# A change to a kernel

A Trainium2 kernel in raw Bass. Each change is traced through the code before it is run; then its result is given, and at the end why.

## The inputs

From the reference program:

~~~python
D_MODEL = 1024
BATCH = 1
SEQ = 256
DEPTH = 4
N_MIXERS = 3
N_LAYERS_A = (DEPTH + 2) // 3
N_LAYERS_B = (DEPTH + 1) // 3
N_LAYERS_C = DEPTH // 3
A_HEADS = 8
A_DK = 128
A_DV = 128
A_QK_W = A_HEADS * A_DK
A_V_W = A_HEADS * A_DV
A_CONV = 4
A_CHUNK = 64
A_IN_W = 2 * A_QK_W + 2 * A_V_W + 2 * A_HEADS
B_DH = 64
B_HEADS = D_MODEL // (2 * B_DH)
B_BLOCK = 128
REL_BUCKETS = 32
REL_MAX_DIST = 128
C_CHUNK = 128
C_HALF = 2 * D_MODEL
C_GROUPS = 8
C_GW = C_HALF // C_GROUPS
N_EXPERTS = 16
N_GROUPS = 4
EXPERTS_PER_GROUP = N_EXPERTS // N_GROUPS
TOP_K = 2
D_EXPERT = 512
DN_ALPHA = (2 * DEPTH) ** 0.25
DN_BETA = (8 * DEPTH) ** -0.25
EPS = 1e-5
kernel_name = "hybrid_deltanet_diffattn_gmlp_groupmoe"
_drawn_inputs = setup_inputs
def setup_inputs(seed: int = 0) -> dict:
    key = jax.random.key(seed)
    ks = iter(jax.random.split(key, 40))
    f32 = jnp.float32
    def nrm(shape, scale):
        return jax.random.normal(next(ks), shape, f32) * scale
    def gain(shape):
        return 1.0 + nrm(shape, 0.02)
    nA, nB, nC = N_LAYERS_A, N_LAYERS_B, N_LAYERS_C
    a_decay = jax.random.uniform(next(ks), (nA, A_HEADS), f32, 1.0, 16.0)
    dt = jnp.exp(jax.random.uniform(next(ks), (nA, A_HEADS), f32, math.log(1e-3), math.log(1e-1)))
    return {
        "x": nrm((BATCH, SEQ, D_MODEL), 1.0),
        "ln_mix_g": gain((DEPTH, D_MODEL)),
        "ln_mix_b": nrm((DEPTH, D_MODEL), 0.02),
        "ln_ffn_g": gain((DEPTH, D_MODEL)),
        "ln_ffn_b": nrm((DEPTH, D_MODEL), 0.02),
        "a_w_in": nrm((nA, D_MODEL, A_IN_W), D_MODEL ** -0.5),
        "a_conv": nrm((nA, A_CONV, 2 * A_QK_W + A_V_W), A_CONV ** -0.5),
        "a_a_log": jnp.log(a_decay),
        "a_dt_bias": dt + jnp.log(-jnp.expm1(-dt)),
        "a_norm_g": gain((nA, A_DV)),
        "a_w_out": nrm((nA, A_V_W, D_MODEL), A_V_W ** -0.5 * DN_BETA),
        "b_w_in": nrm((nB, D_MODEL, 3 * D_MODEL), D_MODEL ** -0.5),
        "b_lambda": nrm((nB, 4, B_DH), 0.1),
        "b_norm_g": gain((nB, 2 * B_DH)),
        "b_w_out": nrm((nB, D_MODEL, D_MODEL), D_MODEL ** -0.5 * DN_BETA),
        "rel_bias": nrm((REL_BUCKETS, B_HEADS), 0.2),
        "c_w_in": nrm((nC, D_MODEL, 2 * C_HALF), D_MODEL ** -0.5),
        "c_ln_g": gain((nC, C_HALF)),
        "c_ln_b": nrm((nC, C_HALF), 0.02),
        "c_w_s": nrm((nC, C_GROUPS, C_CHUNK, C_CHUNK), C_CHUNK ** -0.5),
        "c_b_s": gain((nC, C_GROUPS, C_CHUNK)),
        "c_w_out": nrm((nC, C_HALF, D_MODEL), C_HALF ** -0.5 * DN_BETA),
        "w_router": nrm((D_MODEL, N_EXPERTS), D_MODEL ** -0.5),
        "router_bias": nrm((N_EXPERTS,), 0.01),
        "e_w1": nrm((DEPTH, N_EXPERTS, D_MODEL, D_EXPERT), D_MODEL ** -0.5),
        "e_w3": nrm((DEPTH, N_EXPERTS, D_MODEL, D_EXPERT), D_MODEL ** -0.5),
        "e_w2": nrm((DEPTH, N_EXPERTS, D_EXPERT, D_MODEL), D_EXPERT ** -0.5 * DN_BETA),
    }
def setup_inputs(seed=0):
    import zlib
    import numpy as np
    out = dict(_drawn_inputs(seed))
    spreads = {}
    factors = {'a_norm_g': 2.977, 'b_norm_g': 3.091, 'c_ln_g': 21.365, 'c_ln_b': 46.419, 'c_b_s': 14.085}
    for name, (base, spread) in spreads.items():
        noise = np.random.default_rng([zlib.crc32(name.encode()), seed]).standard_normal(out[name].shape)
        drawn = base * np.exp(spread * noise) if base else spread * noise
        out[name] = __import__('jax').numpy.asarray(drawn.astype(out[name].dtype))
    for name, factor in factors.items():
        out[name] = (out[name] * factor).astype(out[name].dtype)
    return out
~~~

## The kernel

This version passes the check below. Parts that the changes do not touch are left out, as marked.

~~~python
import math
from contextlib import ExitStack
import concourse.bass as bass
from concourse import mybir
F32 = mybir.dt.float32
ACT = mybir.ActivationFunctionType
ALU = mybir.AluOpType
AX = mybir.AxisListType.X
P = 128
D = 1024
SEQ = 256
TT = SEQ // P
KC = D // P
# ... lines 14 to 16 left out
E = 16
GROUPS = 4
# ... lines 19 to 26 left out
CAP = 64
# ... lines 28 to 31 left out
XC = 2 * SEQ + CAP
# ... lines 33 to 35 left out
C_ID, C_NEG, C_LV, C_IDC, C_CUM, C_BLK, C_TRI, C_CD = 0, 128, 192, 576, 640, 768, 896, 1024
# ... lines 37 to 41 left out
C_CHUNK = C_SLOT + Q
C_SB = C_CHUNK + 2 * SEQ // CAP
# ... lines 44 to 62 left out
        for tt in range(TT):
# ... lines 64 to 73 left out
    for i, kind in enumerate(kinds):
# ... lines 75 to 175 left out
def place_units(units):
# ... lines 177 to 184 left out
    for src, last in units:
# ... lines 186 to 192 left out
        for slot, after in free + [(EARLY, None), (LATE, None)]:
            put((i,) + waiting.pop(0), None, slot, after)
        free = []
        for p in range(E // 2):
            for step, part in enumerate(((0, 1), (2, 3), None, (4,), (5,))):
# ... lines 198 to 201 left out
                for slot, after in freed:
                    if waiting:
                        put((i,) + waiting.pop(0), None, slot, after)
# ... lines 205 to 207 left out
def trunk(nc, w, out, kinds=ALL_KINDS, with_moe=True):
# ... lines 209 to 211 left out
    with ExitStack() as ctx:
        def sb(name, shape):
            return ctx.enter_context(nc.sbuf_tensor(name, shape, F32))
        def sem(name):
            return ctx.enter_context(nc.semaphore(name))
        ring = [sb(f"ring{s}", [P, 8, 512]) for s in range(SLOTS)]
        early_slot = sb("early_slot", [P, UNIT])
        H = sb("H", [P, TT, D])
        HT = sb("HT", [P, KC, SEQ])
        gB = sb("gB", [P, D])
        bB = sb("bB", [P, D])
        K_ = sb("consts_sb", [P, C_SB])
        ident = K_[:, C_ID:C_ID + P]
# ... lines 225 to 231 left out
        chunk_base = K_[:, C_CHUNK:C_SB]
        onehot = bB[0:REL_BUCKETS + 1, 0:TOEP]
        work = sb("work", [P, 18432])
        pieces = [[r[:, :, :].rearrange("p a b -> p (a b)")] for r in ring]
        pieces += [[early_slot[:, :]], [work[:, 14336:18432]], [work[:, 0:2048], HT[:, :, :].rearrange("p a b -> p (a b)")]]
# ... lines 237 to 239 left out
        mixrows = work[0:2 * DEPTH, 17408:18432]
# ... lines 241 to 256 left out
        epsc = sb("epsc", [P, 2])
        warm = sb("warm", [P, 1])
        stats = sb("stats", [P, TT, 24])
        mv = sb("mv", [P, TT, 2])
        rs = sb("rs", [P, 4, TT])
# ... lines 262 to 267 stand in the diff
        abr = sb("abr", [P, 8, TT, HEADS])
        gsc = sb("gsc", [P, 8, TT, HEADS])
        egl = sb("egl", [P, TT, HEADS, 2])
        ssq = sb("ssq", [P, 4, TT, HEADS])
        lm = sb("lm", [P, 8])
        sm = sb("sm", [P, HEADS, 8])
        def view(lo, a, b):
            return work[:, lo:lo + a * b].rearrange("p (a b) -> p a b", a=a)
        NW = [view(0, HEADS, CHUNK), view(2560, HEADS, CHUNK)]
        qT, kT, vT = view(512, HEADS, SEQ), view(3072, HEADS, SEQ), view(5120, HEADS, SEQ)
        gate = view(7168, TT, D)
        Ktok, Vtok = [view(9216 + 2048 * n, HEADS, P) for n in range(TT)], [view(10240 + 2048 * n, HEADS, P) for n in range(TT)]
        DT, AT = [view(13312 + 512 * n, HEADS, CHUNK) for n in range(TT)], [view(14336 + 512 * n, HEADS, CHUNK) for n in range(TT)]
        EGB, S = view(15360, HEADS, P), view(16384, HEADS, P)
        XT = [view(17408 + 512 * n, HEADS, CHUNK) for n in range(TT)]
        X, Y, *AM = [HT[:, 2 * n:2 * n + 2, :].rearrange("p a (b c) -> p (a b) c", c=CHUNK) for n in range(4)]
        Tig = Y
        kd = [EGB, Ktok[0]]
        cv = [work[:, 9216 + 256 * n:9472 + 256 * n] for n in range(4)]
        sq = [work[:, 10240 + 512 * n:10752 + 512 * n] for n in range(2)]
        lnr = [work[:, 11264 + 512 * n:11776 + 512 * n] for n in range(2)]
# ... lines 289 to 303 left out
        TB = work[:, 8192:8192 + HEADS * TOEP].rearrange("p (h k) -> p h k", h=HEADS)
        TBr = work[:, 15360:18432]
        flip = work[:, 15104:15232]
        L = [work[:, 11264 + 768 * n:11264 + 768 * n + 768].rearrange("p (m k) -> p m k", m=2) for n in range(2)]
        PA = [work[:, 12800 + 384 * n:12800 + 384 * n + 384] for n in range(2)]
        PT = [work[:, 13568 + 384 * n:13568 + 384 * n + 384] for n in range(2)]
        bO = view(14336, HEADS, SEQ)
        Vb = view(6144, TT, D)
# ... lines 312 to 314 left out
        gC, bC = work[:, 8192:10240], work[:, 10240:12288]
# ... lines 316 to 318 left out
        logitT = work[:, 6144:6144 + SEQ]
        selb = work[:, 2304:2560]
        iota2 = K_[:, C_IOTA:C_IOTA + 2 * CAP]
        XH = view(0, TT, D)
        rt = view(8192, 8, TT * E)
        rg = view(8448, 8, TT * GROUPS)
        pairs = work[:, 8704:9216]
        sel, selgT = view(2048, TT, 2 * CAP), work[:, 2560:2816]
        x_ = view(2816, KC, 2 * CAP)
        sil = [work[:, 3840:4352], work[:, 6784:7296]]
        h_ = [work[:, 4352:4864], work[:, 7296:7808]]
        hT = [view(4864, 4, CAP), view(7808, 4, CAP)]
        y_ = work[:, 5120:6144]
        m_sel, m_x = view(6144, TT, Q), view(6208, KC, Q)
        m_place = view(6464, TT, PASSES * (E + 2))
        m_sil, m_turned = [work[:, 8704 + 512 * n:9216 + 512 * n] for n in range(2)]
# ... lines 335 to 342 stand in the diff
        slot_in = [sem(f"slot_in{s}") for s in range(SLOTS + 3)]
        params_in = sem("params_in")
        masks_in = sem("masks_in")
        ident_in = sem("ident_in")
# ... lines 347 to 355 left out
        var_ready = sem("var_ready")
        rstd_ready = sem("rstd_ready")
        xhat_ready = sem("xhat_ready")
        h_ready = sem("h_ready")
# ... lines 360 to 365 stand in the diff
        x_moved = sem("x_moved")
        baton = sem("baton")
        weights_read = sem("weights_read")
        tap_ready = sem("tap_ready")
# ... lines 370 to 403 left out
        v_chain = sem("v_chain")
        a_chain = sem("a_chain")
        p_chain = sem("p_chain")
        class Chain:
            def __init__(self, eng, s):
                self.eng, self.s, self.n = eng, s, 0
            def then(self, ins):
                ins.then_inc(self.s, 1)
                self.n += 1
            def wait(self):
                self.eng.wait_ge(self.s, self.n)
            def link(self, ins):
                self.then(ins)
                self.wait()
        def wait_data(eng, *key):
            b, n = at[key]
            eng.wait_ge(filled[b], n + 1)
            return bank[b]
        def wait_copy(eng, *key):
            b, n = at[key]
            eng.wait_ge(drained[b], n + 1)
        def reads(j, tt, c, hg):
# ... lines 426 to 431 stand in the diff
        @block.sync
        def _(sp):
            def load(s, src):
                sp.dma_start(ring[s][:, :, :], src).then_inc(slot_in[s], 16)
            def load_expert(s, i, p, q):
# ... lines 437 to 439 left out
                src = w[name][i, e].rearrange("(p m) n -> p m n", p=P)
                share = n // len(pieces[s])
                for c, piece in enumerate(pieces[s]):
                    sp.dma_start(piece.rearrange("p (m n) -> p m n", m=share), src[:, c * share:(c + 1) * share, :]).then_inc(slot_in[s], 16)
            def release(last):
                if last[0] == "moe":
                    _, i, p, step = last
                    if (p, step) == (E // 2 - 1, STEPS):
                        sp.wait_ge(filled[4], at[("moe", i)][4] + E // 2)
                    else:
                        sp.wait_ge(weights_read, p * STEPS + ((STEPS * (E // 2) - 1) * i + step))
                elif last[0] == "gathered":
                    b, n = at[("cg", last[1], KC - 1)]
                    sp.wait_ge(filled[b], n + 1)
                    sp.wait_ge(h_ready, 4 * last[1] + 4)
                else:
                    b, n = at[last]
# ... lines 457 to 465 stand in the diff
                    b, n = at["y", key[0], TT - 1, 1]
                    sp.wait_ge(filled[b], n + 1)
                if src is None:
                    load_expert(slot, *key)
                elif key == 0:
                    for c in range(4):
                        cs = slice(c * P, (c + 1) * P)
                        sp.dma_start(ring[slot][:, :, cs], src[:, :, cs]).then_inc(first_in[c], 16)
                else:
                    load(slot, src)
            for tt in range(TT):
                sp.wait_ge(h_ready, 2 * (2 * n_layers - (0 if with_moe else n_layers)) + tt + 1)
                sp.dma_start(out[0, tt * P:(tt + 1) * P, :], H[:, tt, :]).then_inc(out_done, 16)
            sp.wait_ge(out_done, 16 * TT)
# ... lines 480 to 485 left out
        def bcast(src, n):
            return bass.AP(tensor=src.tensor, offset=src.offset, ap=[[0, P], [1, n]])
        @block.gpsimd
        def _(pool):
# ... lines 490 to 500 left out
            def residual(phase, which, i):
                nonlocal ph
                ph += 1
                pool.wait_ge(rows_in, 32 * ph)
                if phase == last_phase:
                    return
# ... lines 507 to 512 stand in the diff
                if not which:
                    for k in range(KC):
                        wait_data(pool, "ht", phase, k)
                else:
                    pool.wait_ge(xhat_ready, 6 * i + 4)
                for tt in range(TT):
                    if which:
                        own.then(pool.tensor_tensor(H[:, tt, :].rearrange("t (p k) -> t k p", k=KC), XH[:, tt, :].rearrange("t (k p) -> t k p", k=KC),
                                                    gB[:, :].rearrange("t (p k) -> t k p", k=KC), ALU.mult))
                    else:
                        own.then(pool.tensor_tensor(H[:, tt, :], H[:, tt, :], gB[:, :], ALU.mult))
                own.wait()
                for tt in range(TT):
                    pool.tensor_tensor(H[:, tt, :], H[:, tt, :], bB[:, :], ALU.add).then_inc(h_ready, 1)
            def delta(i, j):
                for n in range(8):
                    src = (qT if n < 4 else kT)[:, 2 * (n % 4):2 * (n % 4) + 2, :]
# ... lines 530 to 532 left out
                    pool.tensor_tensor(sq[n % 2].rearrange("p (a b) -> p a b", a=2), src, src, ALU.mult).then_inc(squares, 1)
# ... lines 534 to 539 left out
                def gate_gain(tt, nh):
                    wait_copy(pool, "gate", i, tt, nh)
                    gt = gate[:, tt, nh * 512:(nh + 1) * 512].rearrange("p (h d) -> p h d", d=P)
                    pool.tensor_tensor(gt, gt, angb[:, j, :].unsqueeze(1).to_broadcast([P, 4, P]), ALU.mult).then_inc(gate_ready, 1)
                def mask(tt, lv):
                    for hg in range(2):
# ... lines 546 to 549 left out
                        pool.tensor_tensor(half(AM[lv % 2], hg), half(AT[tt], hg),
                                           level(lv).unsqueeze(1).to_broadcast([P, 4, CHUNK]), ALU.mult).then_inc(masked, 1)
# ... lines 552 to 584 left out
        def _(act):
            own = Chain(act, a_chain)
            a = nc.scalar.activation
            act.dma_start(ident, w["consts"][:, C_ID:C_ID + P]).then_inc(ident_in, 16)
# ... lines 589 to 595 left out
            for dst, src in rows:
                act.dma_start(dst, src).then_inc(rows_for_cols, 16)
# ... lines 598 to 609 left out
            for dst, src in small:
                act.dma_start(dst, src).then_inc(params_in, 16)
# ... lines 612 to 638 left out
            def delta(i, j, nn):
# ... lines 640 to 652 left out
                def silu(c):
                    wait_copy(act, "conv", i, c)
                    dst = (qT, kT)[c // 8][:, c % 8, :]
                    a(dst, cv[c % 4], ACT.Silu).then_inc(silu_qkv, 1)
                def tap(c):
                    ps = wait_data(act, "conv", i, c)
                    if c < 16:
                        if c >= 4:
                            act.wait_ge(silu_qkv, 18 * j + c - 3)
                        dst = cv[c % 4]
                    else:
                        dst = vT[:, c - 16, :]
                    a(dst, ps[:, 0:SEQ], ACT.Copy, scale=convcols[:, j, 72 + c:73 + c]).then_inc(tap_ready, 1)
# ... lines 666 to 748 left out
                def scale_state(tt, c):
                    before = (0, 0) if c else (0, 1)
                    for hg in range(2):
                        act.wait_ge(state_read, reads(j, tt, c, hg))
                        wait_copy(act, "su", i, *before, hg)
# ... lines 754 to 787 left out
            def gmlp(i, j):
# ... lines 789 to 793 left out
                for u in (4, 5, 6, 7, 0, 1, 2, 3):
                    for tt in range(TT):
                        ps = wait_data(act, "z", i, u, tt)
                        dst = v_[:, tt, (u - 4) * 512:(u - 3) * 512] if u >= 4 else u_[:, tt, u * 512:(u + 1) * 512]
# ... lines 798 to 803 left out
            def rows_load(phase, which, i):
# ... lines 805 to 812 left out
                act.dma_start(gB[:, :], bcast(w[g][i], D)).then_inc(rows_in, 16)
                act.dma_start(bB[:, :], bcast(w[b][i], D)).then_inc(rows_in, 16)
            def toeplitz():
                act.wait_ge(rel_out, 16)
                act.dma_start(flip, w["consts"][:, C_FLIP:C_ALL]).then_inc(toep_in, 16)
                for lo, n, off in ((0, P, P), (P, SEQ, 0)):
                    act.dma_start(TBr.rearrange("p (h k) -> p h k", h=HEADS)[:, :, lo:lo + n],
                                  bass.AP(tensor=scratch.tensor, offset=off, ap=[[1, P], [TOEP, HEADS], [1, n]])).then_inc(toep_in, 16)
            def experts(i):
                ahead(ACT.Exp)
                emptied(a(logitT, wait_data(act, "rtq", i)[:, 0:SEQ], ACT.Copy), "rtq", i)
                emptied(a(rt[:, 0, :], wait_data(act, "rt", i)[:, 0:TT * E], ACT.Exp, scale=-1.0), "rt", i)
                wait_copy(act, "rank", i)
                first = at[("moe", i)]
                def pair(it, lead):
                    more = GATHER_STEPS if lead else 0
                    counted = [act.value_load(counts[0:1, bass.ds(it * 2 + j, 1)], min_val=0, max_val=SEQ) for j in range(2)]
                    for j in range(2):
                        b = 2 + j
                        act.wait_ge(filled[b], it * 3 + (first[b] + 1))
# ... lines 833 to 844 left out
                    for j in range(2):
                        b = 2 + j
                        act.wait_ge(filled[b], it * 3 + (first[b] + 2))
                        a(hT[j], bank[b][:, SEQ:].rearrange("p (m c) -> p m c", m=4), ACT.Copy).then_inc(drained[b], 1)
                        if lead and j == 0:
                            for k in range(1, KC, 2):
                                ps = wait_data(act, "cg", i, k)
                                c = KC * i + k
                                emptied(a(xc[:, k, 0:2 * SEQ], ps[:, :], ACT.Identity, scale=lncols[:, c:c + 1], bias=lncols[:, c + 32:c + 33]), "cg", i, k)
                    for j in range(2):
                        b = 2 + j
                        act.wait_ge(filled[b], it * 3 + (first[b] + 3))
# ... lines 857 to 892 left out
        def _(dve):
# ... lines 894 to 907 left out
            def aggregate(ts, blocks):
                nonlocal rsq
                own.wait()
# ... lines 911 to 926 left out
            def normalise(phase, tt):
                for kh in range(2):
                    dst = src = H[:, tt, kh * 512:(kh + 1) * 512]
                    ready = xhat_ready
                    if phase % 2:
                        dst = XH[:, tt, kh * 512:(kh + 1) * 512].rearrange("t (k p) -> t k p", p=P)
                        src = H[:, tt, :].rearrange("t (p k) -> t k p", k=KC)[:, 4 * kh:4 * kh + 4, :]
                    elif tt:
                        src, ready = bank[6 + kh][:, :], drained[6 + kh]
                    v.tensor_scalar(dst, src, mv[:, tt, 0:1], rs[:, 3, tt:tt + 1], ALU.subtract, ALU.mult).then_inc(ready, 1)
            def layer_norm(phase):
                i = phase // 2 - 1
                first = at[("moe", i)]
                def bank_stats(tt, nh):
                    b = 4 + 2 * tt + nh
                    dve.wait_ge(filled[b], first[b] + E // 2)
                    if tt == 0:
                        dve.wait_ge(drained[b], first[b] + E // 2 - 1)
                        sl = H[:, 0, nh * 512:(nh + 1) * 512]
                        v.tensor_tensor(sl, bank[b][:, :], sl, ALU.add).then_inc(drained[b], 1)
                        dve.wait_ge(drained[b], first[b] + E // 2)
# ... lines 948 to 957 left out
                if phase == last_phase:
                    dve.wait_ge(rows_in, 32 * len(phases))
                    for tt in range(TT):
                        if tt:
                            root((tt,))
                        for nh in range(2):
                            c = slice(nh * 512, (nh + 1) * 512)
                            src = bank[6 + nh][:, :] if tt else H[:, tt, c]
                            own.then(v.scalar_tensor_tensor(H[:, tt, c], src, mv[:, tt, 0:1], gB[:, c], ALU.subtract, ALU.mult))
                        own.wait()
# ... lines 968 to 986 left out
            def heads_squares(O_, X2, tt):
                own.wait()
                own.then(v.tensor_tensor(X2, O_(tt), O_(tt), ALU.mult))
            def heads_sums(X2, tt):
                own.wait()
                v.tensor_reduce(ssq[:, 0, tt, :], X2, AX, ALU.add).then_inc(ss_ready, 1)
            def heads_gain(O_, gain, tt):
                own.then(v.tensor_tensor(O_(tt), O_(tt), gain(tt), ALU.mult))
            def heads_scale(nn, O_, scale, tt):
# ... lines 996 to 998 left out
                v.tensor_tensor(O_(tt), O_(tt), ssq[:, 3, tt, :].unsqueeze(2).to_broadcast([P, HEADS, P]), ALU.mult).then_inc(o_ready, 1)
# ... lines 1000 to 1002 left out
            def delta(i, j, nn):
                def rates():
# ... lines 1005 to 1014 left out
                    v.tensor_tensor(abr[:, 7, :, :], abr[:, 6, :, :], gsc[:, 7, 0, :].unsqueeze(1).to_broadcast([P, TT, HEADS]), ALU.mult).then_inc(ab_mid, 1)
                def conv(c):
                    ps = wait_data(dve, "conv", i, c)
                    dve.wait_ge(tap_ready, 24 * j + c + 1)
                    dst = cv[c % 4] if c < 16 else vT[:, c - 16, :]
# ... lines 1020 to 1026 left out
                def normed(n):
                    dve.wait_ge(rnorm, 8 * j + n + 1)
                    dst = (qT if n < 4 else kT)[:, 2 * (n % 4):2 * (n % 4) + 2, :]
                    sc = float(P) ** -0.5 if n < 4 else 1.0
                    v.scalar_tensor_tensor(dst, dst, sc, lnr[n % 2].rearrange("p (a b) -> p a b", a=2), ALU.mult, ALU.mult).then_inc(qk_normed, 1)
# ... lines 1032 to 1040 left out
                own.wait()
                emptied(v.tensor_scalar(gsc[:, 2, :, :], ps[:, 0:16].rearrange("p (t h) -> p t h", t=TT), -1.0, None, ALU.mult), "G", i)
                v.tensor_tensor(gsc[:, 3, :, :], gsc[:, 1, :, :], gsc[:, 0, :, :], ALU.subtract).then_inc(gcol_ready, 1)
# ... lines 1044 to 1075 left out
                def inverse(tt):
# ... lines 1077 to 1079 left out
                    for lv in range(1, LEVELS):
# ... lines 1081 to 1091 left out
                        if tt and lv == 2:
                            dve.wait_ge(head_squares, j + 1)
                            v.tensor_reduce(ssq[:, 0, 0, :], EGB, AX, ALU.add).then_inc(ss_ready, 1)
# ... lines 1095 to 1132 left out
                own.wait()
                heads_scale(nn, out_of, 1.0, 1)
            def attention(i, j, lam_init):
                if j == 0:
                    own.link(v.tensor_tensor(lamb[:, 0:4:2, :], lamb[:, 0:4:2, :], lamb[:, 1:4:2, :], ALU.mult))
                    v.tensor_reduce(lm[:, 0:2], lamb[:, 0:4:2, :], AX, ALU.add).then_inc(lam_dot, 1)
# ... lines 1139 to 1198 left out
            def route(i):
                wait_copy(dve, "rt", i)
                R = [rt[:, n, :] for n in range(8)]
                V3 = lambda n: rt[:, n, :].rearrange("p (t e) -> p t e", t=TT)
# ... lines 1203 to 1205 left out
                def ranks(x, sets, outp):
# ... lines 1207 to 1214 left out
                    own.wait()
                    own.link(v.tensor_reduce(outp, pairs[:, 256:256 + n * 8].rearrange("p (n c) -> p n c", c=8), AX, ALU.add))
                G4 = lambda n: rt[:, n, :].rearrange("p (g e) -> p g e", e=4)
                ranks(R[2], TT * GROUPS, R[3])
                own.link(v.scalar_tensor_tensor(R[4], R[3], 2.0, R[2], ALU.is_lt, ALU.mult))
                own.link(v.tensor_reduce(rg[:, 0, :], G4(4), AX, ALU.add))
                ranks(rg[:, 0, :], TT, rg[:, 1, :])
                own.link(v.tensor_scalar(rg[:, 2, :], rg[:, 1, :], 1.0, None, ALU.is_lt))
                v.scalar_tensor_tensor(G4(7), G4(3), 2.0, rg[:, 2, :].unsqueeze(2).to_broadcast([P, TT * GROUPS, 4]), ALU.is_lt, ALU.mult).then_inc(mask_ready, 1)
                dve.wait_ge(mask_ready, i + 1)
                own.link(v.tensor_tensor(R[5], R[7], R[1], ALU.mult))
                own.link(v.tensor_reduce(rs[:, 1, :], V3(5), AX, ALU.add))
                own.link(v.reciprocal(rs[:, 2, :], rs[:, 1, :]))
                own.link(v.tensor_tensor(gates, V3(5), rs[:, 2, :].unsqueeze(2).to_broadcast([P, TT, E]), ALU.mult))
            def rank(i):
                ps = wait_data(dve, "rank", i)
                p0 = place[:, :, 0:E]
                own.link(v.tensor_tensor(p0, ps[:, 0:TT * E].rearrange("p (t e) -> p t e", t=TT),
                                         rt[:, 7, :].rearrange("p (t e) -> p t e", t=TT), ALU.mult))
                own.link(v.tensor_scalar(p0, p0, -1.0, None, ALU.add))
            def experts(i, nres):
                route(i)
                rank(i)
                first = at[("moe", i)]
                def columns(first_col, cap):
                    return lncols[:, first_col:first_col + KC].unsqueeze(2).to_broadcast([P, KC, cap])
                g_col, b_col = KC * i, 32 + KC * i
                iota = iota2[:, 0:CAP]
# ... lines 1243 to 1247 left out
                def pair_x(g):
                    sl = x_[:, 4 * g:4 * g + 4, :]
                    v.tensor_tensor(sl, bank[g][:, :].rearrange("p (k c) -> p k c", k=4),
                                    lncols[:, g_col + 4 * g:g_col + 4 * g + 4].unsqueeze(2).to_broadcast([P, 4, 2 * CAP]), ALU.mult).then_inc(x_scaled, 1)
                def pair_x_shift(g):
                    sl = x_[:, 4 * g:4 * g + 4, :]
                    v.tensor_tensor(sl, sl, lncols[:, b_col + 4 * g:b_col + 4 * g + 4].unsqueeze(2).to_broadcast([P, 4, 2 * CAP]),
                                    ALU.add).then_inc(drained[g], 1)
                for tt in range(TT):
                    for j in range(2):
                        ins = v.tensor_scalar(sel[:, tt, CAP * j:CAP * (j + 1)], iota, place[:, tt, j:j + 1], None, ALU.is_equal)
                ins.then_inc(sel_ready, 1)
                ps = wait_data(dve, "rank", i)
                for n in range(1, PASSES):
# ... lines 1262 to 1299 stand in the diff
                    for tt in range(TT):
                        own.then(v.tensor_tensor(H[:, tt, :].rearrange("t (p k) -> t k p", k=KC), XH[:, tt, :].rearrange("t (k p) -> t k p", k=KC),
                                                 gB[:, :].rearrange("t (p k) -> t k p", k=KC), ALU.mult))
                    own.wait()
                    for tt in range(TT):
                        v.tensor_tensor(H[:, tt, :], H[:, tt, :], bB[:, :], ALU.add).then_inc(h_ready, 1)
                def scattered(s):
                    for b in range(4, 8):
                        dve.wait_ge(drained[b], s + first[b])
                        dve.wait_ge(filled[b], s + (first[b] + 1))
                        v.tensor_tensor(part(b), bank[b][:, :], part(b), ALU.add).then_inc(drained[b], 1)
                def pair(it, lead):
                    more = GATHER_STEPS if lead else 0
                    counted = [dve.value_load(counts[0:1, bass.ds(it * 2 + j, 1)], min_val=0, max_val=SEQ) for j in range(2)]
                    def over_sel(it, j, n):
                        b0 = dve.snap(steps_done)
                        dve.wait_ge(baton, b0)
                        for tt in range(TT):
                            at_n = m_place[:, tt, bass.ds(n * (E + 2) + (it * 2 + j), 1)]
                            ins = v.tensor_scalar(m_selg[:, tt, :].rearrange("p (a b) -> p a b", b=Q), iota2[:, 0:Q].unsqueeze(1).to_broadcast([P, 4, Q]), at_n, gates[:, tt, bass.ds(it * 2 + j, 1)], ALU.is_equal, ALU.mult)
                            if lead:
                                ins = v.tensor_scalar(m_sel[:, tt, :], iota2[:, 0:Q], at_n, None, ALU.is_equal)
                        if not lead:
                            start = dve.value_load(starts[0:1, bass.ds(it * 2 + j, 1)], min_val=0, max_val=2 * SEQ - CAP)
                            ins = v.tensor_copy(m_x, xc[:, :, bass.ds(nc.s_assert_le(start + (n * Q + Q), 2 * SEQ), Q)])
                        ins.then_inc(baton, 1)
                    def move_x(j):
                        start = dve.value_load(starts[0:1, bass.ds(it * 2 + (2 + j), 1)], min_val=0, max_val=2 * SEQ)
                        v.tensor_copy(x_[:, :, CAP * j:CAP * (j + 1)], xc[:, :, bass.ds(start, CAP)]).then_inc(x_moved, 1)
# ... lines 1329 to 1356 left out
                                    for b in range(4, 8):
                                        ins = v.tensor_tensor(part(b), bank[b][:, :], part(b), ALU.add)
                                    ins.then_inc(baton, 1)
                                    dve.reg_add(steps_done, steps_done, PASS_STEPS + more)
# ... lines 1361 to 1368 stand in the diff
                            move_x(j)
                    steps = dve.snap(steps_done)
                    dve.wait_ge(baton, steps)
                    if not lead:
                        scattered(it - 1)
                    blocks = TT * P // Q
                    at_b = [spread[:, q, bass.ds(it * blocks, blocks)].unsqueeze(2).to_broadcast([P, blocks, Q]) for q in range(2)]
                    b3 = selb.rearrange("p (n c) -> p n c", c=Q)
                    v.tensor_tensor(b3, slot_no.unsqueeze(1).to_broadcast([P, blocks, Q]), at_b[0], ALU.is_equal).then_inc(selb_step, 1)
# ... lines 1378 to 1380 left out
                    v.transpose(selgT, selb).then_inc(sel_ready, 1)
# ... lines 1382 to 1386 left out
            own.then(v.memset(before[:, :, :], 0.0))
            own.then(v.memset(starts[:, :], 0))
            v.memset(place[:, :, :], -1.0).then_inc(baton, 1)
# ... lines 1390 to 1400 left out
            for i, kind in enumerate(kinds):
                j = kinds[:i].count(kind)
                if kind == 0:
# ... lines 1404 to 1406 left out
                elif kind == 1:
# ... lines 1408 to 1411 left out
                    for tt in range(TT):
# ... lines 1413 to 1415 left out
                        own.wait()
# ... lines 1417 to 1435 left out
        def _(pe):
            mm, tr = nc.tensor.matmul, nc.tensor.transpose
# ... lines 1438 to 1452 left out
            def ht_chunks(phase):
                if phase and phase % 2 == 0:
                    i = phase // 2 - 1
                    for tt, ks in ((0, range(6)), (1, range(6)), (0, (6, 7)), (1, (6, 7))):
                        for k in ks:
# ... lines 1458 to 1460 left out
                            elif k % 4 == 0:
                                b = 6 + k // 4
                                pe.wait_ge(drained[b], at[("moe", i)][b] + E // 2)
# ... lines 1464 to 1467 left out
                src = XH if phase % 2 else H
# ... lines 1469 to 1752 left out
            def experts(i):
# ... lines 1754 to 1770 left out
                def gather(g):
                    for k in range(4):
                        for tt in range(TT):
                            ins = mm(bank[g][:, k * 2 * CAP:(k + 1) * 2 * CAP], XH[:, tt, (4 * g + k) * P:(4 * g + k + 1) * P], sel[:, tt, :],
# ... lines 1775 to 1777 left out
                def up(b, x, w1, w3, later=None, then=None):
                    for k in range(KC):
                        if later is not None and k == then[0]:
                            later(*then[1:])
# ... lines 1782 to 1785 left out
                def turn(b, h):
                    for m in range(4):
                        c = SEQ + m * CAP
                        ins = tr(bank[b][:, c:c + CAP], h[CAP:, m * P:(m + 1) * P], ident[CAP:, CAP:])
# ... lines 1790 to 1797 left out
                def narrow_turn(b):
                    for tt in range(TT):
                        tr(bank[b][:, tt * P:(tt + 1) * P], m_selg[:, tt, :], ident)
                    for m in range(4):
                        for half in range(2):
                            ins = mm(bank[b][CAP * half:CAP * (half + 1), SEQ + Q * m:SEQ + Q * (m + 1)], m_h[CAP:, CAP * m:CAP * (m + 1)],
                                     ident[CAP:, CAP + Q * half:CAP + Q * (half + 1)], start=True, stop=True, skip_group_check=True)
# ... lines 1805 to 1813 left out
                def down(b, h, w2):
                    for m in range(4):
                        for nh in range(2):
                            ins = mm(bank[b][nh * CAP:(nh + 1) * CAP, :], h[:, m, :], w2[m][:, nh * 512:(nh + 1) * 512],
                                     start=m == 0, stop=m == 3, skip_group_check=True)
# ... lines 1819 to 1825 stand in the diff
                    done(gather(g)[1], "first", i, g)
                wait_copy(pe, "rank", i)
                def bring_h(tt):
                    for nh in range(2):
                        b = 4 + 2 * tt + nh
                        pe.wait_ge(drained[b], E // 2 - 1 + first[b])
                        mm(bank[b][:, :], ident, H[:, tt, nh * 512:(nh + 1) * 512], start=True, stop=False, skip_group_check=True)
# ... lines 1833 to 1839 stand in the diff
                        for nh in range(2):
                            b = 4 + 2 * tt + nh
                            pe.wait_ge(drained[b], s + first[b])
                            if b == 7 and last_wait is not None:
                                last_wait(3, 1)
                            mm(bank[b][:, :], selgT[:, tt * P:(tt + 1) * P], y_[:, nh * 512:(nh + 1) * 512], start=tt not in onto_h, stop=True,
                               skip_group_check=tt in onto_h).then_inc(filled[b], 1)
# ... lines 1847 to 1857 stand in the diff
                    counted = [pe.value_load(counts[0:1, bass.ds(it * 2 + j, 1)], min_val=0, max_val=SEQ) for j in range(2)]
                    def free(b, n):
                        pe.wait_ge(drained[b], it * PAIR_TURNS[b] + (first[b] + n))
                    def pass_free(b):
                        if lead:
                            pe.wait_ge(drained[b], at[("cg", i, b - 4)][1])
                        else:
                            pe.wait_ge(drained[b], it + (first[b] - 1))
                    def second_half():
                        wait_copy(pe, "first", i, 1)
# ... lines 1868 to 1872 left out
                    if lead:
                        wait_copy(pe, "first", i, 0)
                    for j in range(2):
# ... lines 1876 to 1888 left out
                        with pe.If(counted[j] > CAP):
                            with pe.Fori(1, PASSES) as n:
                                with pe.If(counted[j] > n * Q + Q):
# ... lines 1892 to 1895 left out
                                    if lead:
                                        for k in range(KC):
                                            for tt in range(TT):
                                                ins = mm(bank[4][:, k * Q:(k + 1) * Q], XH[:, tt, k * P:(k + 1) * P], m_sel[:, tt, :], start=tt == 0, stop=tt == TT - 1)
# ... lines 1900 to 2015 left out
~~~

## The check

Each version is built for the chip and then run in the instruction-level simulator with its race detector on. The run must end, and the outputs must be finite and agree with the reference within bounds. A version can fail by a data race, a semaphore race, a deadlock, NaN or inf, wrong values, a read of memory that it has not written, or a refusal by the build. The simulator fills memory that was never written with NaN and refuses most reads of bytes that still belong to an earlier tile.

## Change 1, to the kernel above

~~~diff
--- before.py
+++ after.py
@@ -262,6 +262,7 @@
         placed = sb("placed", [P, TT, 2, E + 2])
         place, gates = placed[:, :, 0, :], placed[:, :, 1, 0:E]
         spread = sb("spread", [P, 2, E // 2 * TT * P // Q])
+        spots = ctx.enter_context(nc.sbuf_tensor("spots", [P, 2 * TT], mybir.dt.uint32))
         counts = ctx.enter_context(nc.sbuf_tensor("counts", [1, E], mybir.dt.int32))
         starts = ctx.enter_context(nc.sbuf_tensor("starts", [1, E + 2], mybir.dt.int32))
         before = sb("before", [P, 2, 8 + E])
@@ -335,8 +336,8 @@
         m_y, m_selg = gB[:, 0:512], gB[:, 512:512 + TT * 2 * CAP].rearrange("p (a b) -> p a b", a=TT)
         m_h = bB[:, 0:512]
         xc = view(9728, KC, XC)
-        sel_all = HT[:, 0:4, :].rearrange("p (t a) b -> p t (a b)", t=TT)
-        slots = HT[:, 4:6, :].rearrange("p a b -> p (a b)")
+        ht_flat = HT[:, :, :].rearrange("p a b -> p (a b)")
+        xr = [ht_flat[:, 0:D], ht_flat[:, D:2 * D], y_, work[:, 9728 + 6 * XC:9728 + 6 * XC + D]]
         bank = [ctx.enter_context(nc.psum_tensor(f"bank{b}", [P, 512], F32)) for b in range(8)]
         filled = [sem(f"filled{b}") for b in range(8)]
         drained = [sem(f"drained{b}") for b in range(8)]
@@ -360,6 +361,9 @@
         mask_ready = sem("mask_ready")
         sel_ready = sem("sel_ready")
         spread_set = sem("spread_set")
+        spots_ready = sem("spots_ready")
+        rows_out = sem("rows_out")
+        rows_back = sem("rows_back")
         selb_step = sem("selb_step")
         silu_h = sem("silu_h")
         x_scaled = sem("x_scaled")
@@ -426,6 +430,7 @@
             return 6 * j + 2 * (2 * tt + c - 1) + hg + 1
         def emptied(ins, *key):
             ins.then_inc(drained[at[key][0]], 1)
+        choice_rows = nc.dram_tensor("choice_rows", [2 * SEQ, D], F32, kind="Internal").ap()
         scratch = nc.dram_tensor("toeplitz_rows", [HEADS, TOEP], F32, kind="Internal").ap()
         lnp = {1: ("ln_mix_g", "ln_mix_b"), 0: ("ln_ffn_g", "ln_ffn_b")}
         block = ctx.enter_context(nc.Block())
@@ -457,9 +462,15 @@
                     sp.wait_ge(filled[b], n + 1)
             for tt in range(TT):
                 sp.dma_start(H[:, tt, :], w["x"][0, tt * P:(tt + 1) * P, :]).then_inc(x_ready[tt], 16)
+            brought = 0
             for key, src, slot, after in loads:
                 if key == 1:
                     sp.wait_ge(rows_for_cols, N_ROWS)
+                if after is not None and after[0] == "moe" and after[1] == brought:
+                    sp.wait_ge(rows_out, 16 * 2 * TT * (brought + 1))
+                    for c in range(4):
+                        sp.dma_start(xr[c], choice_rows[c * P:(c + 1) * P, :]).then_inc(rows_back, 16)
+                    brought += 1
                 if after is not None:
                     release(after)
                 elif slot == LATE:
@@ -507,6 +518,11 @@
                 own.then(pool.tensor_scalar(gB[:, :], gB[:, :], ALPHA, None, ALU.mult))
                 pool.tensor_scalar(bB[:, :], bB[:, :], ALPHA, None, ALU.mult).then_inc(rows_scaled, 1)
                 if which and with_moe:
+                    pool.wait_ge(spots_ready, i + 1)
+                    for n in range(2):
+                        for tt in range(TT):
+                            pool.indirect_dma_start(choice_rows, bass.IndirectOffsetOnAxis(ap=spots[:, n * TT + tt:n * TT + tt + 1], axis=0),
+                                                    XH[:, tt, :], None).then_inc(rows_out, 16)
                     return
                 pool.wait_ge(rows_scaled, ph)
                 own.wait()
@@ -1262,38 +1278,31 @@
                     own.then(v.tensor_scalar(m_place[:, :, n * (E + 2):n * (E + 2) + E], place[:, :, 0:E], -1.0 * Q * (n + 1), None, ALU.add))
                 own.then(v.tensor_copy(before[:, 0, 9:8 + E], ps[:, 2 * E:3 * E - 1]))
                 emptied(v.tensor_copy(counts[0:1, :], ps[0:1, 2 * E:3 * E]), "rank", i)
+                own.wait()
+                for n in range(4):
+                    src, dst = before[:, n % 2, :], before[:, 1 - n % 2, :]
+                    own.link(v.tensor_tensor(dst[:, 8:], src[:, 8:], src[:, 8 - (1 << n):8 + E - (1 << n)], ALU.add))
+                offset = before[:, 0, 8:]
+                V3 = lambda n: rt[:, n, :].rearrange("p (t e) -> p t e", t=TT)
+                own.link(v.scalar_tensor_tensor(V3(0), place[:, :, 0:E], 1.0, offset.unsqueeze(1).to_broadcast([P, TT, E]), ALU.add, ALU.add))
+                own.link(v.tensor_tensor(rt[:, 1, :], rt[:, 0, :], rt[:, 7, :], ALU.mult))
+                own.then(v.tensor_reduce(rg[:, 0, 0:TT], V3(1), AX, ALU.max))
+                own.link(v.tensor_reduce(rg[:, 1, 0:TT], V3(1), AX, ALU.add))
+                own.then(v.tensor_scalar(spots[:, 0:TT], rg[:, 0, 0:TT], -1.0, None, ALU.add))
+                v.scalar_tensor_tensor(spots[:, TT:], rg[:, 1, 0:TT], -1.0, rg[:, 0, 0:TT], ALU.add, ALU.subtract).then_inc(spots_ready, 1)
+                own.then(v.tensor_copy(starts[0:1, 0:E], offset[0:1, :]))
+                for g in range(2):
+                    wait_data(dve, "first", i, g)
+                    pair_x(g)
+                    dve.wait_ge(x_scaled, 2 * i + g + 1)
+                    pair_x_shift(g)
                 for a in range(4):
                     for tb in range(4):
                         out = spread[Q * a:Q * (a + 1), :, :].rearrange("p q (n t b) -> p t q n b", t=TT, b=4)
                         ins = v.tensor_copy(out[:, :, :, :, tb], placed[Q * tb:Q * (tb + 1), :, :, a // 2:E:2])
                 ins.then_inc(spread_set, 1)
-                for g in range(2):
-                    wait_data(dve, "first", i, g)
-                    pair_x(g)
-                    dve.wait_ge(x_scaled, 2 * i + g + 1)
-                    pair_x_shift(g)
+                own.then(v.memset(xc[:, :, 2 * SEQ:], 0.0))
                 own.wait()
-                for n in range(4):
-                    src, dst = before[:, n % 2, :], before[:, 1 - n % 2, :]
-                    own.link(v.tensor_tensor(dst[:, 8:], src[:, 8:], src[:, 8 - (1 << n):8 + E - (1 << n)], ALU.add))
-                offset = before[:, 0, 8:]
-                own.then(v.tensor_copy(starts[0:1, 0:E], offset[0:1, :]))
-                own.then(v.tensor_tensor(slots.rearrange("p (a b) -> p a b", b=CAP), iota.unsqueeze(1).to_broadcast([P, 2 * SEQ // CAP, CAP]),
-                                         chunk_base.unsqueeze(2).to_broadcast([P, 2 * SEQ // CAP, CAP]), ALU.add))
-                own.then(v.memset(xc[:, :, 2 * SEQ:], 0.0))
-                V3 = lambda n: rt[:, n, :].rearrange("p (t e) -> p t e", t=TT)
-                own.link(v.scalar_tensor_tensor(V3(0), place[:, :, 0:E], 1.0, offset.unsqueeze(1).to_broadcast([P, TT, E]), ALU.add, ALU.add))
-                own.link(v.tensor_tensor(rt[:, 1, :], rt[:, 0, :], rt[:, 7, :], ALU.mult))
-                own.then(v.tensor_reduce(rg[:, 0, 0:TT], V3(1), AX, ALU.max))
-                own.link(v.tensor_reduce(rg[:, 1, 0:TT], V3(1), AX, ALU.add))
-                own.link(v.tensor_tensor(rg[:, 2, 0:TT], rg[:, 1, 0:TT], rg[:, 0, 0:TT], ALU.subtract))
-                for tt in range(TT):
-                    own.link(v.tensor_scalar(sel_all[:, tt, :], slots, rg[:, 0, tt:tt + 1], None, ALU.is_equal))
-                    ins = v.scalar_tensor_tensor(sel_all[:, tt, :], slots, rg[:, 2, tt:tt + 1], sel_all[:, tt, :], ALU.is_equal, ALU.add)
-                    if tt:
-                        ins.then_inc(sel_ready, 1)
-                    else:
-                        own.then(ins)
                 def update_h():
                     dve.wait_ge(spread_set, i + 1)
                     dve.wait_ge(rows_scaled, 2 * i + 1)
@@ -1361,8 +1370,12 @@
                     if lead:
                         for k in range(0, KC, 2):
                             ps = wait_data(dve, "cg", i, k)
+                            if k == 6:
+                                wait_data(dve, "cg", i, 7)
                             emptied(v.tensor_scalar(xc[:, k, 0:2 * SEQ], ps[:, :], lncols[:, g_col + k:g_col + k + 1],
                                                     lncols[:, b_col + k:b_col + k + 1], ALU.mult, ALU.add), "cg", i, k)
+                        own.then(v.memset(xc[:, 6, 2 * SEQ:], 0.0))
+                        own.wait()
                         for k in range(KC):
                             wait_copy(dve, "cg", i, k)
                         for j in range(2):
@@ -1819,7 +1832,7 @@
                             head = ins if m + nh == 0 else head
                     return head, ins
                 first = at[("moe", i)]
-                ready = (E // 2 + 2) * i
+                ready = (E // 2 + 1) * i
                 pe.wait_ge(sel_ready, ready + 1)
                 for g in range(2):
                     fill("first", i, g)
@@ -1833,7 +1846,7 @@
                 def scatter(s, last_wait=None, onto_h=()):
                     steps = pe.snap(steps_done)
                     pe.wait_ge(baton, steps)
-                    pe.wait_ge(sel_ready, s + (ready + 3))
+                    pe.wait_ge(sel_ready, s + (ready + 2))
                     for b in (2, 3):
                         pe.wait_ge(drained[b], s * 3 + (first[b] + 3))
                     for tt in range(TT):
@@ -1847,11 +1860,11 @@
                 def compact():
                     steps = pe.snap(steps_done)
                     pe.wait_ge(baton, steps)
-                    pe.wait_ge(sel_ready, ready + 2)
+                    pe.wait_ge(rows_back, 64 * (i + 1))
                     for k in range(KC):
                         ps = fill("cg", i, k)
-                        for tt in range(TT):
-                            ins = mm(ps[:, :], XH[:, tt, k * P:(k + 1) * P], sel_all[:, tt, :], start=tt == 0, stop=tt == TT - 1)
+                        for c in range(4):
+                            ins = tr(ps[:, c * P:(c + 1) * P], xr[c][:, k * P:(k + 1) * P], ident)
                         done(ins, "cg", i, k)
                 def pair(it, lead):
                     more = GATHER_STEPS if lead else 0
~~~

### Trace

1. The diff in order.
 - New SBUF tile `spots` [P, 4], uint32.
 - `sel_all` and `slots` in HT go; `xr` is four [P, 1024] pieces: two halves of HT, `y_`, and work from `9728 + 6 * XC`.
 - New semaphores `spots_ready`, `rows_out`, `rows_back`.
 - New DRAM tensor `choice_rows` [512, 1024].
 - SP: wait on `rows_out`, then four loads into `xr`, before the first load released by this layer's moe.
 - Pool: wait on `spots_ready`, then four indirect scatters of XH rows.
 - DVE: prefix sums and slot numbers move earlier, `spots` is written, pair_x precedes the spread copies, and the xc tail memset is last.
 - DVE in the lead pair: one more data wait at k == 6, and a memset of the k = 6 tail.
 - PE: sel_ready bases become 9 per layer; `compact` transposes `xr` after `rows_back`.

2. Addresses. SEQ = 256 and CAP = 64 give XC = 576. `xc = view(9728, KC, XC)` covers 9728 to 14336. Chunk 5 is 12608:13184, chunk 6 is 13184:13760, chunk 7 is 13760:14336. `xr[3]` starts at 9728 + 3456 = 13184 and ends at 14208. It holds all of chunk 6, its tail 13696:13760 included, and columns 0:448 of chunk 7. The tail of chunk 7 (14272:14336) lies outside. `y_` is 5120:6144, clear of logitT and m_sel at 6144. HT is 2048 columns, so xr[0] and xr[1] fill it exactly.

3. Slot numbers. `V3(0)` is place + 1 + offset and the product with rt[7] masks it. The max is the larger slot plus one, the sum holds both. `spots[:, 0:2]` is max - 1; `spots[:, 2:4]` is (sum - 1) - max, the smaller slot. With top 2 over 256 tokens the slots are 0 to 511, each once, so every row of `choice_rows` is written and no index repeats. The Trainium skill's DMA page requires unique indices within one scatter; this holds. The prefix loop ends in before[:, 0] after four steps (0 to 1 to 0 to 1 to 0). A cast to uint32 of small whole numbers is exact.

4. The scatter. Pool waits `spots_ready, i + 1`, whose increment sits on the second write of `spots`; the DMA thus starts after both on the strict FIFO DVE queue. XH was normalised before routing, so its bytes are ordered too. Four DMAs add 16 each: 64 per layer. SP waits `16 * 2 * TT * (brought + 1)`, 64 for layer 0 and 256 for layer 3. Only the full total satisfies it, and Pool cannot issue the next layer's four before that layer's `spots_ready`. The read of `choice_rows` is ordered.

5. Does SP block itself? The rows are brought before `release(after)`, for the first load whose `after` is ("moe", brought). EARLY and LATE have `after` None, and LATE waits for the mixer's "y". A load released by the previous layer's moe has after[1] = i - 1, not brought. The `gathered` release waits for the last "cg", but step 0 comes earlier in the enumeration than the None part. `rows_back` reaches 64 * (i + 1), the value PE awaits. No cycle shows here.

6. Sel_ready. Per layer there is now one increment for `sel` and eight for `selgT`: 9 = E // 2 + 1. `scatter(0)` waits ready + 2, the first selgT; scatter(7) waits ready + 9. The removed sel_all increment was the former second one. The counts agree.

7. Compact. Chunk k of slots c * 128 onward is `tr(ps[:, c * P:(c + 1) * P], xr[c][:, k * P:(k + 1) * P], ident)`: [128, 128] into 128 columns, four of them filling one 2 KiB bank. The layout equals the old product of XH chunk and selection. For k = 0 and k = 7 the source columns are 0:128 and 896:1024.

8. Do the evacuations overwrite `xr[3]` too soon? ACT writes odd chunks; 1, 3 and 5 end at 13184, and chunk 7 is written only after its own data wait, when every transpose is done. DVE writes chunk 6 with `wait_data(dve, "cg", i, 7)` first. PE needs bank 5 for k = 7, freed by ACT's chunk 1, so that wait is met. `y_` is next written by ACT after its "cg" 7 wait in the same queue. The k = 6 tail is zeroed again afterwards and `own.wait()` precedes move_x. These close.

9. What of the other write to this range? The setup still has `own.then(v.memset(xc[:, :, 2 * SEQ:], 0.0))`, now after pair_x and the sixteen spread copies. For chunk 6 it writes 13184 + 512 = 13696 to 13760. Those are columns 512:576 of `xr[3]`. The SP load `sp.dma_start(xr[c], ...)` with c = 3 writes the same bytes on all 128 partitions.

10. What orders the two? The DMA's chain is DVE `spots_ready`, Pool scatters, `rows_out`, SP. The memset comes after the `spots_ready` instruction on DVE, so the chain does not cover it. SP waits for neither v_chain nor `spread_set` before the four loads. In the other direction DVE waits only for "first", x_scaled and its own chain before the memset, never `rows_back`. The following `own.wait()` orders DVE with itself alone. PE's `baton` and `rows_back` waits come after the DMA has landed. Nothing orders memset and DMA.

11. Consequence. If the DMA lands first, the memset zeroes 64 features of slots 384 to 511, in transpose k = 4. If it lands after, the values are right, because the later memset restores the tail. In between stand four [128, 512]-sized vector ops and sixteen copies against two DMA stages, each with a fixed cost near 2 µs by the skill's DMA page besides its transfer. The pair is unordered whichever comes first, in layer 0 already.

12. Remaining places. HT under xr[0:2] was last read by the router matmuls, before "rt" was evacuated and DVE routed. The `gathered` load over XH and HT waits for "cg" 7, which follows `rows_back` and hence `rows_out`, so the scatter's reads of XH are over. `spots` is rewritten next layer only after these.

13. Weighing: slot numbers, counts and the reuse of chunks 6 and 7 hold. The one fault found is the tail memset against the row load into `xr[3]`, unordered on every schedule and met in the first moe layer. Wrong values would be a possible secondary effect. The forecast is a data race.

Verdict before the run: it fails with a data race (chance of passing: 12 in 100).

### Result

The version failed with a data race.

~~~text
RaceCondition: Single-core race (core 0)
WRITE(work) without proper synchronization with prior op WRITE(work) which is DVE instruction #292, but this WRITE is only synchronized with DVE instructions through #270. The current op is SDMA packets on HWDGE queue of SP (qSPDynamicHW) engines 0,1,2,3,4,5,6,7,8,9,10,11,12,13,14,15 (#26 on engine 0).
Prior Instruction I-3544 : DVE Memset out=[dt.float32@work_set+10240:[[18432, 128], [576, 8], [1, 64]]] mode=Const constant=0  update:S[v_chain]++1
Current Instruction I-91 :  SP DMACopy out=[dt.float32@work_set+13184:[[18432, 128], [1, 1024]]] in=[dt.float32@choice_rows_set+393216:[[1024, 128], [1, 1024]]] queue=qSPDynamicHW mode=Copy oob_is_err=True cce_op=AluOpType.bypass single_packet=False ant_dge_precooked=True  update:S[rows_back]+=16
~~~

## Trying a fix

Steps 9 and 10 found it: Memset I-3544 at work+10240 reaches chunk 6's tail, inside the load I-91 into `xr[3]` at 13184. That tail is already zeroed after the transposes, so the setup memset has only to leave chunk 6 out; chunk 7's tail lies beyond the load.

~~~diff
--- before.py
+++ after.py
@@ -1302,5 +1302,6 @@
                         ins = v.tensor_copy(out[:, :, :, :, tb], placed[Q * tb:Q * (tb + 1), :, :, a // 2:E:2])
                 ins.then_inc(spread_set, 1)
-                own.then(v.memset(xc[:, :, 2 * SEQ:], 0.0))
+                own.then(v.memset(xc[:, 0:6, 2 * SEQ:], 0.0))
+                own.then(v.memset(xc[:, 7, 2 * SEQ:], 0.0))
                 own.wait()
                 def update_h():
~~~

The two memsets now end at 13184 and cover 14272:14336, while the load writes 13184:14208, so no byte is shared. Chunk 6's tail still gets its zeros in the lead pair before `move_x`. The chain count grows by one statically on DVE and `own.wait()` follows it. What remains is a fault that this race hid, in the indirect scatter or in left-out readers of `y_` and HT; the printed order gives none. Chance of passing: 84 in 100.

The patched version passed the check.

The run confirms that memset and row load no longer touch the same bytes and that no further fault shows in the simulator; the patched version was not run on a chip. The patch cures the fault: columns 13696:13760 are left to the lead pair's memset. It adds no wait and gives up no part of the change, at the price of one more DVE instruction. Placing the old memset before the `spots_ready` instruction would be another mend (not run).

## Why change 1 failed

The rule that decides the case is that two writes to the same bytes need an order, and the message states it. The chain that releases the load, through the scatters and `rows_out`, starts at `spots_ready`, which vouches only for DVE work issued up to it.

A chip has the same hazard: the Trainium skill's overview calls unsynced concurrent access to the same memory real. If the memset lands after the load but before PE's transposes, 64 features of slots 384 to 511 become zero (not run).

In the starting kernel no DMA wrote that range in this phase, among the printed lines.

The trace in hindsight. The forecast was right, and by the cause reported. Steps 9 and 10 decided it: the overlap and the missing order in both directions.

Incomplete: step 11 counts "four [128, 512]-sized vector ops and sixteen copies" between `spots_ready` and the memset. Both counts are right, but the `starts` copy is a further op that it omits. With it 21 instructions stand in between, which fits the message's #270 and #292.

False in part: step 10 says that PE's `baton` and `rows_back` waits come after the DMA has landed. Only `rows_back` waits for it; the `baton` wait stands before that one in `compact` and does not wait for the load. The finding is untouched, since neither wait orders the memset with the load.

The patched version settles the doubts of steps 5 to 8 for the simulator: SP's order, the `sel_ready` base, the transposes and the chunk 6 guard. Steps 5, 8 and 12 lean partly on left-out lines for the load order, ACT's next write to `y_` and the router's HT reads.

To carry over. When a change lands a DMA in part of a buffer that is already in use, list every read and write of those bytes, strided tail fills included, and check that each stands before the signal that releases the DMA or after a wait on its completion.
